# A change to a kernel

A Trainium2 kernel in raw Bass. Each change is traced through the code before it is run; then its result is given, and at the end why.

## The inputs

From the reference program:

~~~python
D_MODEL = 1024
BATCH = 1
SEQ = 256
DEPTH = 2
MEM_LEN = 256
N_MIXERS = 2
N_LAYERS_A = (DEPTH + 1) // 2
N_LAYERS_B = DEPTH // 2
MEM_HEADS = 4
MEM_HEAD_DIM = 128
MEM_W = MEM_HEADS * MEM_HEAD_DIM
CHUNK = 128
A_WIDTH = D_MODEL
A_GROUPS = 8
A_GROUP_DIM = A_WIDTH // A_GROUPS
MLA_HEADS = 8
Q_LORA = 512
KV_LORA = 256
NOPE_DIM = 128
ROPE_DIM = 64
V_DIM = 128
QK_DIM = NOPE_DIM + ROPE_DIM
ROPE_BASE = 10000.0
Q_BLOCK = 128
N_GROUPS = 4
EXPERTS_PER_GROUP = 8
N_EXPERTS = N_GROUPS * EXPERTS_PER_GROUP
TOP_K = 2
EXPERT_FF = 256
TOKEN_BLOCK = 2048
EPS = 1e-6
N_A_LAYERS = (DEPTH + 1) // 2
N_B_LAYERS = DEPTH // 2
HEAD_DIM = 64
ATTN_SCALE = HEAD_DIM ** -0.5
A_DILATED = ((128, 1), (512, 4), (2048, 16))
A_N_GROUPS = 3
A_HEADS_PER_GROUP = D_MODEL // HEAD_DIM
A_HEADS = A_N_GROUPS * A_HEADS_PER_GROUP
A_GROUP_WIDTH = A_HEADS_PER_GROUP * HEAD_DIM
A_IN_COLS = A_N_GROUPS * 3 * A_GROUP_WIDTH
B_HEADS = D_MODEL // HEAD_DIM
B_WIDTH = B_HEADS * HEAD_DIM
def setup_inputs(seed=0):
    out = dict(first_inputs(seed))
    for name, value in second_inputs(seed + 1).items():
        if name != "x":
            out[name + "_2"] = value
    return out
def setup_inputs(seed=0):
    import zlib
    import numpy as np
    out = dict(_drawn_inputs(seed))
    spreads = {}
    factors = {'mem_norm_g': 3.932,
     'mem_qn_g': 2.844,
     'mem_kn_g': 4.848,
     'b_q_norm_g': 5.319,
     'b_kv_norm_g': 2.891,
     'b_qn_g': 3.58,
     'b_kn_g': 3.843,
     'moe_b_group': 5.043,
     'moe_b_expert': 4.476,
     'b_ada_2': 2.771,
     'norm_mix_2': 8.0,
     'norm_ffn_2': 3.989,
     'rel_bias_2': 4.653,
     'a_q_norm_2': 8.0,
     'a_k_norm_2': 8.0,
     'b_f_bias_2': 41.877,
     'b_q_norm_2': 8.0,
     'b_k_norm_2': 8.0,
     'router_group_b_2': 8.0,
     'router_expert_b_2': 8.0}
    for name, (base, spread) in spreads.items():
        noise = np.random.default_rng([zlib.crc32(name.encode()), seed]).standard_normal(out[name].shape)
        drawn = base * np.exp(spread * noise) if base else spread * noise
        out[name] = __import__('jax').numpy.asarray(drawn.astype(out[name].dtype))
    for name, factor in factors.items():
        out[name] = (out[name] * factor).astype(out[name].dtype)
    return out
~~~

## The kernel

This version passes the check below. Parts that the changes do not touch are left out, as marked.

~~~python
from contextlib import ExitStack
import numpy as np
import concourse.bass as bass
from concourse import mybir
F32 = mybir.dt.float32
F32R = mybir.dt.float32r
I32 = mybir.dt.int32
U32 = mybir.dt.uint32
BF16 = mybir.dt.bfloat16
ALU = mybir.AluOpType
ACT = mybir.ActivationFunctionType
X = mybir.AxisListType.X
P = 128
T = 256
TT = T // P
# ... lines 16 to 21 left out
FF = 256
PIECE = 2048
BANK = 512
S2 = 2 * T
# ... lines 26 to 32 stand in the diff
        self.base = 0
    def at(self, n):
        return self.sem, self.base + n
    def passed(self, n):
        self.base += n
# ... lines 38 to 73 left out
        self.sem, self.n = sem, 0
# ... lines 75 to 79 left out
    out, at = [], 0
# ... lines 81 to 85 left out
def build(nc, A, out, stop=99):
    ctx = ExitStack()
    with ctx:
# ... lines 89 to 96 left out
        def sbuf(stack, name, shape, dt=F32):
            uniq[0] += 1
            return stack.enter_context(nc.sbuf_tensor(f"{name}_{uniq[0]}", shape, dt))
# ... lines 100 to 106 left out
        PS = ctx.enter_context(nc.psum_tensor("PS", [P, 8, BANK], F32))
# ... lines 108 to 114 left out
        def expert_pieces(n, aside):
            def gate_up(e):
                return [(e, 0), (e + 1, 0), (e, 1), (e + 1, 1)]
            order = gate_up(0)
            for e in range(0, n, 2):
                if e + 2 < n:
                    order += gate_up(e + 2)
# ... lines 122 to 141 left out
        c_moe0 = experts("moe0", 32, ASIDE[0])
# ... lines 143 to 146 left out
        c_moe1 = experts("moe1", 32, ASIDE[1])
        c_ain2 = weight("a_w_in_2", 8, [512] * 18)
        c_aout2 = weight_amid("a_w_out_2", 8, [512] * 2, [1, 0], 2)
        c_moe2 = experts("moe2", 16, ASIDE[2])
        c_bin2 = weight("b_w_in_2", 8, [512] * 3 + [16] + [512] * 3)
        c_bout2 = weight_amid("b_w_out_2", 8, [512] * 2, [1, 0], 2)
        c_moe3 = experts("moe3", 16, ASIDE[3])
# ... lines 154 to 171 left out
        zero = sbuf(ctx, "zero", [P, BANK], BF16)
# ... lines 173 to 271 left out
        def rms_rows_passed():
            for s, n in ((sq_ready, 1), (ms_ready, 1), (rt_ready, 1), (xn_ready, TT)):
                s.passed(n)
# ... lines 275 to 277 left out
        def norm_to_T(src, gain, shift, dst, keep=None, normed=False):
            with ExitStack() as st:
# ... lines 280 to 284 left out
                def _(act):
                    if not normed:
                        on_act(act)
                    for b in (0, 1):
                        act.wait_ge(*xt_ready.at(b + 1))
                        for k in (2 * b, 2 * b + 1):
                            nc.scalar.activation(dst[:, k, :], PS[:, b, (k % 2) * T:(k % 2 + 1) * T], ACT.Identity,
                                                 scale=gain[:, k:k + 1],
# ... lines 293 to 317 left out
            xt_ready.passed(4)
# ... lines 319 to 328 left out
        def modulation(l, n, halves):
            lo, hi = n
            dlink(nc.vector.tensor_tensor(mod[:, l, lo:hi], ada_out[:, 48 * l + lo:48 * l + hi], col("b_ada_2", hi - lo, 48 * l + lo), ALU.add))
            for w in halves:
                at, name = ((8, "norm_mix_2"), (32, "norm_ffn_2"))[w]
                nc.vector.scalar_tensor_tensor(mod_gain[:, l, w, :], mod[:, l, at:at + 8], 1.0, col(name, 8, 8 * l), ALU.add, ALU.mult)
        def project_rows(srcT, k, first, widths, evac, cut=BANK, ada=None, after=None, aside=None, router=None, gate=None, ada_last=0, shift=None):
# ... lines 336 to 352 left out
            with nc.Block() as block:
# ... lines 354 to 366 left out
                def _(pe):
                    if aside:
                        aside["tensor"](pe)
                    if gate is not None:
                        for j in range(KT):
                            last = nc.tensor.matmul(PS[:, 6 + j // 4, (j % 4) * P:(j % 4 + 1) * P],
                                                    gate[:, j:j + 1].to_broadcast([P, P]), ident[:], start=True, stop=True)
# ... lines 374 to 409 left out
                def _(dve):
                    nonlocal after
                    done = 0
                    if gate is not None:
# ... lines 414 to 417 left out
                    for i, (c, t, o, n, b) in enumerate(units):
# ... lines 419 to 431 left out
                        if i % 2 == 1 or evac.only == "dve":
# ... lines 433 to 436 left out
                            elif sum(ada):
# ... lines 438 to 474 left out
        def project_heads(srcT, first, jobs, aside=None):
            turns = [i for i, job in enumerate(jobs) if job["hd"]]
            with ExitStack() as st:
# ... lines 478 to 494 left out
                def _(pe):
                    def turn(q):
                        pe.wait_ge(*normed.at(q + 1))
                        if q >= 2:
                            pe.wait_ge(*taken_a.at(q - 1))
                            pe.wait_ge(*taken_b.at(q - 1))
                        for b in range(2):
                            for i in range(4):
                                k, t = 2 * b + i // 2, i % 2
                                last = nc.tensor.transpose(PS[:, 4 + 2 * (q % 2) + b, i * P:(i + 1) * P],
                                                           z[:, q % 2, t, k * P:(k + 1) * P], ident[:])
                            last.then_inc(turned.sem, 1)
# ... lines 507 to 586 left out
        def project_heads_split(srcT, first, jobs, splits=3, rows=None, norm=None, side=None, load_last=None):
            turns = [i for i, job in enumerate(jobs) if job["hd"]]
            with ExitStack() as st:
# ... lines 590 to 622 left out
                def _(pe):
                    def turn(q):
                        pe.wait_ge(*normed.at(q + 1))
                        if q >= 2:
                            pe.wait_ge(*taken_a.at(q - 1))
                            pe.wait_ge(*taken_b.at(q - 1))
                        for b in range(2):
                            for i in range(4):
                                k, t = 2 * b + i // 2, i % 2
                                last = nc.tensor.transpose(PS[:, 4 + 2 * (q % 2) + b, i * P:(i + 1) * P],
                                                           z[:, q % 2, t, k * P:(k + 1) * P], ident[:])
                            last.then_inc(turned.sem, 1)
# ... lines 635 to 719 left out
                def _(dve):
                    def low(i, ks):
                        if i >= len(jobs):
                            return
                        if ks[0] == 0:
                            dve.wait_ge(*stream.landed(chunk(i)))
                        w = stream.view(chunk(i), KT)
                        for k in ks:
                            dve.wait_ge(*w_high.at(KT * i + k + 1))
                            nc.vector.tensor_tensor(wk[:, (KT * i + k) % splits, 1, :], w[:, k, :], wk[:, (KT * i + k) % splits, 0, :].bitcast(F32),
                                                    ALU.subtract).then_inc(w_low.sem, 1)
                        if ks[-1] == KT - 1:
                            dve.wait_ge(*w_low.at(KT * i + KT))
                            nc.vector.sem_inc(chunk_used, 1)
# ... lines 734 to 744 left out
                    for i, job in enumerate(jobs):
# ... lines 746 to 758 left out
                        low(i + 1, range(splits + 2, splits + 3))
# ... lines 760 to 763 left out
                        low(i + 1, range(splits + 3, KT))
                        low(i + 2, range(0, splits))
# ... lines 766 to 772 left out
            for s, k in ((h_even, KT // 2), (h_odd, KT // 2), (h_low, KT), (xt_ready, 4 if norm is not None else 0)):
                s.passed(k)
            for s in (w_high, w_low, w_used):
                s.passed(KT * len(jobs))
            for s, k in ((copied, len(jobs)), (turned, 2 * len(turns)), (squared, len(turns)),
                         (mean_ready, len(turns)), (root_ready, len(turns)), (normed, len(turns)), (taken_a, len(turns)), (taken_b, len(turns))):
                s.passed(k)
        def rows_to_T(jobs):
            moved, taken = sig("t_ready"), sig("t_taken")
            banks = [jobs[i:i + 4] for i in range(0, len(jobs), 4)]
            with nc.Block() as block:
                @block.tensor
                def _(pe):
                    for b, group in enumerate(banks):
                        if b >= 8:
                            pe.wait_ge(*taken.at(b - 7))
                        for i, (src, dst, scale) in enumerate(group):
# ... lines 790 to 792 left out
                def empty(eng, b):
                    for i, (src, dst, scale) in enumerate(banks[b]):
                        n = src.shape[1]
                        ps = PS[0:n, b % 8, i * P:(i + 1) * P]
                        if eng is nc.scalar:
                            if scale is None:
                                last = nc.scalar.copy(dst, ps)
                            else:
                                last = nc.scalar.activation(dst, ps, ACT.Copy, scale=scale)
                        elif scale is None:
                            last = nc.vector.tensor_copy(dst, ps)
                        else:
                            last = nc.vector.tensor_scalar(dst, ps, scale, None, ALU.mult)
# ... lines 806 to 819 left out
            moved.passed(len(banks))
            taken.passed(len(banks))
        def attention(heads, causal, key_bias=None, key_loaded=None, row_scale=None):
# ... lines 823 to 829 left out
            with ExitStack() as st:
# ... lines 831 to 838 left out
                def _(pe):
# ... lines 840 to 854 left out
                    def turn(i):
                        pe.wait_ge(*probs_ready.at(i + 1))
                        if i >= 1:
                            pe.wait_ge(*pT_ready.at(i))
                        for y in range(2):
                            for b, (kt, t) in enumerate(blocks):
                                last = nc.tensor.transpose(PS[:, 4 + y, b * P:(b + 1) * P],
                                                           p[:, i % 3, y, at[t] + kt * P:at[t] + (kt + 1) * P], ident[:])
                        last.then_inc(pT_moved.sem, 1)
# ... lines 864 to 880 left out
                    for i in range(n + 3):
                        if i < n:
                            scores(i)
                        if 2 <= i <= n + 1:
                            turn(i - 2)
# ... lines 886 to 923 left out
                def _(act):
                    for i in range(n + 2):
# ... lines 926 to 931 left out
                        if i < n:
# ... lines 933 to 935 left out
                            for t in range(TT):
                                for y in range(2):
                                    dst = p[:, i % 3, y, at[t]:at[t] + width[t]]
                                    src = PS[:, 2 * (i % 2) + y, at[t]:at[t] + width[t]] if key_bias is None else dst
                                    scale = -1.0 if key_bias is not None else 1.0 if row_scale is None else row_scale[:, t, 2 * i + y:2 * i + y + 1]
                                    last = nc.scalar.activation(dst, src, ACT.Exp, scale=scale,
                                                                bias=mx[:, i % 3, 0 if row_scale is None else 3, t, y:y + 1], accum_out=mx[:, i % 3, 1, t, y:y + 1])
                            last.then_inc(exp_ready.sem, 1)
            for s, k in ((scores_ready, n), (max_ready, n), (exp_ready, n), (probs_ready, n), (pT_moved, n), (pT_ready, n),
                         (out_ready, n), (out_taken, n)):
                s.passed(k)
        def dilated_attention(heads, bias, bias_load):
            n = len(heads) // 2
            with ExitStack() as st:
# ... lines 950 to 973 left out
                def _(pe):
# ... lines 975 to 991 left out
                    def turn(i, j):
                        t, y, kt = PIECES[j]
                        c = 6 * i + j
                        if j == 0:
                            pe.wait_ge(*probs_ready[0].at(i + 1))
                            if i >= 1:
                                pe.wait_ge(*out_taken.at(i))
                        if j == 2:
                            pe.wait_ge(*probs_ready[1].at(i + 1))
                        if c >= 2:
                            pe.wait_ge(*pT_ready.at(c - 1))
                        for s in range(3):
                            last = nc.tensor.transpose(PS[:, 6 + c % 2, s * P:(s + 1) * P], logits(i, t, y)[:, s, kt * P:(kt + 1) * P], ident[:])
                        last.then_inc(pT_moved.sem, 1)
# ... lines 1006 to 1015 left out
                    for i in range(n + 1):
                        if i:
                            turn(i - 1, 0)
                            turn(i - 1, 1)
                        if i < n:
                            scores1(i, 0, (0, 1))
                        if i:
                            turn(i - 1, 2)
                            turn(i - 1, 3)
# ... lines 1025 to 1027 left out
                        if i:
                            turn(i - 1, 4)
                            turn(i - 1, 5)
# ... lines 1031 to 1037 left out
                def _(dve):
# ... lines 1039 to 1041 left out
                    def scale(i, t):
# ... lines 1043 to 1053 left out
                    for i in range(n + 1):
                        if i < n:
                            scale(i, 0)
# ... lines 1057 to 1064 left out
                        if i < n:
                            scale(i, 1)
                @block.scalar
                def _(act):
                    def exp(i, t):
                        for y in range(2):
                            act.wait_ge(*logits_ready[t].at(2 * i + y + 1))
                            last = nc.scalar.activation(logits(i, t, y), logits(i, t, y), ACT.Exp, scale=-1.0,
# ... lines 1073 to 1089 left out
            for t in range(TT):
                for s, k in ((scores_ready, (n, 2 * n)[t]), (logits_ready, 2 * n), (exp_ready, n), (probs_ready, n)):
                    s[t].passed(k)
            for s, k in ((pT_moved, 6 * n), (pT_ready, 6 * n), (out_ready, n), (out_taken, n)):
                s.passed(k)
            for b in bias_loaded:
                b.passed(3 * 16 * n)
        def add_rows(gate):
            def evac(eng, c, n, t, ps):
                r = x[:, t, c:c + n]
                if gate is not None:
                    dlink(nc.vector.tensor_tensor(ps, ps, gate[:, c:c + n], ALU.mult))
# ... lines 1102 to 1105 left out
        def far_from_here(name, at, back, program):
            dense_programs[name].append((at, back, nc.cur_bb, [(s, s.base) for s in names.values()], program))
        def place_dense_programs(name, eng):
            for n, (at, back, ahead_of_branch, bases, program) in enumerate(dense_programs[name]):
# ... lines 1110 to 1116 left out
                if n + 1 < len(dense_programs[name]) or back[0] == "r":
                    ENGINES[name].br(back)
        ENGINES = {"tensor": nc.tensor, "scalar": nc.scalar, "vector": nc.vector, "gpsimd": nc.gpsimd}
        def moe(m, first, E, gain, shift, gate, then):
# ... lines 1121 to 1123 left out
            NP = E // 2
            XB = ((0, 1, 2, 3), (4, 5, 6, 7))
            wr, br = router_weights(m)
            with ExitStack() as st:
# ... lines 1128 to 1134 left out
                slot_of = sbuf(st, "slot_of", [P, NP])
# ... lines 1136 to 1149 left out
                hr = sbuf(st, "hidden_rows", [P, 2, 2, FF])
# ... lines 1151 to 1154 left out
                back = sbuf(st, "back", [P, 2, P], F32R)
                slot_w = sbuf(st, "slot_w", [P, 2, 1])
                aside = ASIDE[m]
                first_down = sbuf(st, "first_down", [P, 2, PIECE])
                aside_at = [first_down[:, 0, :], first_down[:, 1, :], hT[:].rearrange("p k t -> p (k t)"), mem_kv[:]][0:aside]
# ... lines 1160 to 1168 stand in the diff
                hid = flat[:, 2048:3072].rearrange("p (b f t) -> p b f t", b=2, f=2)
                cb = flat[:, 3072:4096].rearrange("p (j t) -> p j t", j=4)
                combT = flat[0:E, 4096:4096 + T]
# ... lines 1172 to 1189 left out
                down_ready, picked_ready, back_ready, slot_w_ready = sig("down_ready"), sig("picked_ready"), sig("back_ready"), sig("slot_w_ready")
                y_high, y_low, combined, y_ready = sig("y_high"), sig("y_low"), sig("y_combined"), sig("y_ready")
                y_gated, rows_gated = sig("y_gated"), sig("rows_gated")
# ... lines 1193 to 1217 left out
                def _(sp):
# ... lines 1219 to 1224 left out
                    if then == "store":
                        for n in range(2 * TT):
                            c, t = n // TT, n % TT
                            sp.wait_ge(*x_added.at(n + 1))
                            nc.sync.dma_start(out[:, t, c * BANK:(c + 1) * BANK], x[:, t, c * BANK:(c + 1) * BANK]).then_inc(out_stored.sem, 16)
                        sp.wait_ge(*out_stored.at(16 * 2 * TT))
                @block.gpsimd
                def _(pool):
                    def padded(t):
                        return xsT[:].rearrange("p k t s -> p k (t s)")[:, :, t * HALF:S2 + 2 * HALF]
                    def first_windows(starts):
                        pool.wait_ge(*tail_zeroed.at(1))
                        for h in range(2):
                            ks = slice(4 * h, 4 * h + 4)
# ... lines 1239 to 1264 left out
                    for i in range(1, NP):
# ... lines 1266 to 1277 left out
                def _(pe):
# ... lines 1279 to 1292 left out
                    if gate is not None:
                        for k in range(KT):
                            last = nc.tensor.matmul(PS[:, 6 + k // 4, (k % 4) * P:(k % 4 + 1) * P],
                                                    gate[:, k:k + 1].to_broadcast([P, P]), ident[:], start=True, stop=True)
                        last.then_inc(gate_made.sem, 1)
                    keep_busy(3, 18 if gate is None else 3)
# ... lines 1299 to 1303 left out
                    for h in range(2):
                        for t in range(TT):
# ... lines 1306 to 1308 left out
                            elif t == 1 and gate is not None:
# ... lines 1310 to 1316 left out
                    def rows_by_half(bank, columns):
                        for j, column in enumerate(columns):
                            for t in range(TT):
                                last = nc.tensor.matmul(PS[t * WIN:(t + 1) * WIN, bank, j * P:(j + 1) * P],
                                                        sc[:, column, t:t + 1].to_broadcast([P, WIN]), ident[:], start=True, stop=True)
# ... lines 1322 to 1341 left out
                    def down_all(e):
# ... lines 1343 to 1345 left out
                        for f2 in range(2):
                            for t in range(TT):
                                for c in range(2):
                                    last = nc.tensor.matmul(PS[:, 2 * t + c, :], hid[:, e % 2, f2, t * P:(t + 1) * P],
                                                            wd[:, f2, c * BANK:(c + 1) * BANK], start=False,
                                                            stop=e == E - 1 and f2 == 1, skip_group_check=True)
                        last.then_inc(dense_down.sem, 1)
                    def gate_up(i, half_of_k):
                        for y in range(2):
                            pe.wait_ge(*stream.landed(piece(2 * i + y, half_of_k)))
                        if i == 0 and half_of_k == 1:
                            pe.wait_ge(*win_ready.at(8))
                        if half_of_k == 0:
                            pe.wait_ge(*win_ready.at(4 * (i + 1) + (4 if i else 0)))
                            if i >= 2:
                                pe.wait_ge(*turn_taken.at(i - 1))
                        for k in range(4 * half_of_k, 4 * half_of_k + 4):
                            for q in range(4):
                                lanes = slice(q * HALF, (q + 1) * HALF)
                                last = nc.tensor.matmul(PS[lanes, 4 + i % 2, :].rearrange("p (g f) -> p g f", g=2),
                                                        xf[:, i % 2, k, lanes], gate_up_weights(2 * i + q % 2, k),
                                                        start=k == 0, stop=k == KT - 1)
                        last.then_inc((half_ready, z_ready)[half_of_k].sem, 1)
                    def turn(i):
                        pe.wait_ge(*hid_ready.at(i + 1))
# ... lines 1371 to 1383 stand in the diff
                                    last = nc.tensor.matmul(PS[lanes, 6 + c, :], hs[:, i % 2, f2, lanes],
                                                            down_weights(2 * i + q % 2)[:, f2, c * BANK:(c + 1) * BANK], start=f2 == 0, stop=f2 == 1)
                            last.then_inc(down_ready.sem, 1)
                    def combine(i):
                        if i == 0:
                            pe.wait_ge(*rank_rows_taken.at(1))
# ... lines 1390 to 1395 stand in the diff
                                    lanes = slice(t * WIN, (t + 1) * WIN)
                                    last = nc.tensor.matmul(PS[:, 2 * t + c, :], back[lanes, i % 2, :], yk(i, h, c)[lanes],
                                                            start=i == 0 and h == 0, stop=i == NP - 1 and h == 1, skip_group_check=True)
                            if i == NP - 1:
                                last.then_inc(y_ready.sem, 1)
                            elif c == 1:
                                last.then_inc(combined.sem, 1)
                    pe.wait_ge(*table_ready.at(1))
                    def every_token(pe):
# ... lines 1405 to 1423 left out
                        for b in range(4):
                            pe.wait_ge(*xt_taken.at(4 + b + 1))
                            nc.tensor.matmul(PS[:, b, :], zero[:, 0:P], zero[:], start=True, stop=False, skip_group_check=True)
# ... lines 1427 to 1433 left out
                        nc.tensor.sem_inc(half_ready.sem, NP)
                        nc.tensor.sem_inc(z_ready.sem, NP)
                        nc.tensor.sem_inc(turned.sem, NP)
                        nc.tensor.sem_inc(down_ready.sem, 2 * NP)
                        nc.tensor.sem_inc(combined.sem, NP - 1)
                        pe.wait_ge(*dense_down.at(E))
                        nc.tensor.sem_inc(y_ready.sem, 2)
                    far_from_here("tensor", f"many_{m}", block.end_bb, every_token)
                    nc.tensor.br_cond(fits(nc.tensor) > 0, on_true=f"few_{m}", on_false=f"many_{m}")
                    nc.switch_bb(f"few_{m}")
# ... lines 1444 to 1461 stand in the diff
                    nc.tensor.sem_inc(gate_ready.sem, E)
                    nc.tensor.sem_inc(rs_rows.sem, 1)
                    nc.tensor.sem_inc(ct_ready.sem, 1)
# ... lines 1465 to 1469 left out
                def _(act):
# ... lines 1471 to 1476 left out
                    for t in range(TT):
                        nc.scalar.activation(xn_split[:, 0, t], x[:, t, :], ACT.Copy, scale=rs[:, t:t + 1]).then_inc(xn_high.sem, 1)
                    if gate is not None:
# ... lines 1480 to 1485 left out
                    for h in range(2):
                        for t in range(TT):
                            b = 2 * h
                            act.wait_ge(*xs_ready.at(4 * h + 2 * t + 1))
                            for k in (2 * b, 2 * b + 1):
                                last = nc.scalar.activation(xsT[:, k, t, 0:T], PS[:, XB[t][b], (k % 2) * T:(k % 2 + 1) * T], ACT.Identity,
                                                            scale=gain[:, k:k + 1], bias=shift[:, k:k + 1] if shift is not None else 0.0)
# ... lines 1493 to 1499 left out
                    def every_token(act):
                        take_ranks_and_weights(act)
                        act.wait_ge(*ct_ready.at(1))
                        nc.scalar.copy(combT, PS[0:E, 4, 0:T]).then_inc(ct_sb.sem, 1)
                        for e in range(E):
                            act.wait_ge(*gate_ready.at(e + 1))
                            if e >= 2:
                                act.wait_ge(*hid_ready.at(e - 1))
                            nc.scalar.activation(sg[:, e % 2, :], PS[:, 4 + e % 2, :], ACT.Silu).then_inc(silu_ready.sem, 1)
                        nc.scalar.sem_inc(y_high.sem, 2 * NP)
                    far_from_here("scalar", f"every_silu_{m}", f"rejoin_act_{m}", every_token)
                    before_branch = nc.cur_bb
                    nc.scalar.br_cond(fits(nc.scalar) > 0, on_true=f"silu_{m}", on_false=f"every_silu_{m}")
                    nc.switch_bb(f"silu_{m}", parent=before_branch)
                    def high(i):
                        for c in range(2):
                            act.wait_ge(*down_ready.at(2 * i + c + 1))
                            if c == 1 and 2 * i + 1 >= aside:
                                nc.scalar.sem_inc(chunk_used, 2 if 2 * i >= aside else 1)
                            if c == 0:
# ... lines 1520 to 1526 stand in the diff
                                nc.scalar.copy(yk(i, 0, c), gated[:, c, :]).then_inc(y_high.sem, 1)
                    nc.scalar.sem_inc(ct_sb.sem, 1)
                    nc.scalar.activation(stat[:, 2, 30:31], ones_f[:, 0:1], ACT.Silu)
                    take_ranks_and_weights(act)
                    for i in range(NP):
# ... lines 1532 to 1535 left out
                        nc.scalar.activation(hr[:, i % 2, 0, :], PS[:, 4 + i % 2, 0:FF], ACT.Silu).then_inc(silu_ready.sem, 1)
                        if i:
                            high(i - 1)
                    high(NP - 1)
                    nc.scalar.sem_inc(silu_ready.sem, E - NP)
# ... lines 1541 to 1544 left out
                    if then == "norm":
                        for n in range(2 * TT):
                            c, t = n // TT, n % TT
                            act.wait_ge(*x_added.at(n + 1))
                            nc.scalar.activation(junk[:, 0:BANK], x[:, t, c * BANK:(c + 1) * BANK], ACT.Square, accum_out=stat[:, 0, n:n + 1]).then_inc(sq_ready.sem, 1)
# ... lines 1550 to 1553 left out
                        nc.scalar.activation(x_normed[:, 1, :], x[:, 1, :], ACT.Copy, scale=rs[:, 1:2])
# ... lines 1555 to 1558 left out
                def _(dve):
# ... lines 1560 to 1651 left out
                    for q in range(4):
                        lanes = slice(q * HALF, (q + 1) * HALF)
                        of = slice(q // 2 * E + q % 2, (q // 2 + 1) * E, 2)
                        nc.vector.tensor_scalar(w2[lanes, 0, 0:NP], tot[lanes, 0, of], col("lane")[lanes], None, ALU.is_gt).then_inc(lanes_ready.sem, 1)
                    for q in range(4):
                        lanes = slice(q * HALF, (q + 1) * HALF)
                        of = slice(q // 2 * E + q % 2, (q // 2 + 1) * E, 2)
                        dve.wait_ge(*lanes_ready.at(q + 1))
                        nc.vector.scalar_tensor_tensor(slot_of[lanes], tot[lanes, 1, of], col("lane_next")[lanes], w2[lanes, 0, 0:NP], ALU.add, ALU.mult).then_inc(lanes_ready.sem, 1)
                    dve.wait_ge(*table_ready.at(1))
                    def every_token(dve):
# ... lines 1663 to 1691 left out
                        dve.wait_ge(*dense_down.at(E))
                        nc.vector.sem_inc(chunk_used, 3 * E - aside - dense_used(E - 3))
                        nc.vector.sem_inc(turn_taken.sem, NP)
                        nc.vector.sem_inc(picked_ready.sem, NP)
                        nc.vector.sem_inc(back_ready.sem, NP)
                        nc.vector.sem_inc(slot_w_ready.sem, NP)
                        nc.vector.sem_inc(y_low.sem, 2 * NP)
                        if gate is not None:
                            nc.vector.sem_inc(y_gated.sem, 2 * NP)
                            for t in range(TT):
                                ps = PS[:, 2 * t:2 * t + 2, :].rearrange("p b n -> p (b n)")
                                nc.vector.tensor_tensor(ps, ps, grow[:], ALU.mult).then_inc(rows_gated.sem, 1)
                    far_from_here("vector", f"every_product_{m}", f"rejoin_dve_{m}", every_token)
# ... lines 1705 to 1707 left out
                    def hidden(i):
                        dve.wait_ge(*silu_ready.at(i + 1))
                        nc.vector.tensor_tensor(hr[:, i % 2, 1, :], PS[:, 4 + i % 2, FF:2 * FF], hr[:, i % 2, 0, :], ALU.mult).then_inc(hid_ready.sem, 1)
                    def take_turned(i):
                        dve.wait_ge(*turned.at(i + 1))
                        nc.vector.tensor_copy(hs[:, i % 2].rearrange("p f s -> p (f s)"), PS[:, 4 + i % 2, 0:FF]).then_inc(turn_taken.sem, 1)
                    def slots(i):
                        if i == 0:
                            dve.wait_ge(*lanes_ready.at(8))
                            dve.wait_ge(*rank_rows_taken.at(1))
                            dve.wait_ge(*weight_rows_taken.at(1))
                        nc.vector.tensor_scalar(picked[:], ranks, slot_of[:, i:i + 1], None, ALU.is_equal).then_inc(picked_ready.sem, 1)
                        dve.wait_ge(*picked_ready.at(i + 1))
                        nc.vector.tensor_tensor_reduce(weighed[:], picked[:], weights, 1.0, 0.0, ALU.mult, ALU.add,
                                                       slot_w[:, i % 2, :]).then_inc(slot_w_ready.sem, 1)
                        if i >= 2:
                            dve.wait_ge(*combined.at(i - 1))
                        nc.vector.tensor_tensor(back[:, i % 2, :], picked[:, 0:P], picked[:, P:2 * P], ALU.add).then_inc(back_ready.sem, 1)
                    def gate_rows(i, c):
                        if gate is None:
                            return
                        dve.wait_ge(*down_ready.at(2 * i + c + 1))
                        dve.wait_ge(*slot_w_ready.at(i + 1))
                        nc.vector.scalar_tensor_tensor(gated[:, c, :], PS[:, 6 + c, :], slot_w[:, i % 2, :], grow[:, c * BANK:(c + 1) * BANK],
                                                       ALU.mult, ALU.mult).then_inc(y_gated.sem, 1)
                    def low(i, c):
                        dve.wait_ge(*y_high.at(2 * i + c + 1))
                        high = yk(i, 0, c).bitcast(F32)
                        if gate is None:
                            nc.vector.scalar_tensor_tensor(yk(i, 1, c), PS[:, 6 + c, :], slot_w[:, i % 2, :], high,
                                                           ALU.mult, ALU.subtract).then_inc(y_low.sem, 1)
# ... lines 1739 to 1762 stand in the diff
                    nc.vector.sem_inc(c_ready.sem, 1)
                    nc.vector.sem_inc(comb_parts.sem, 2)
                    nc.vector.sem_inc(up_taken.sem, E)
# ... lines 1766 to 1770 left out
                    if gate is not None:
                        dve.wait_ge(*rows_gated.at(TT))
                    for c in range(2):
                        dve.wait_ge(*y_ready.at(c + 1))
                        for t in range(TT):
                            r = x[:, t, c * BANK:(c + 1) * BANK]
# ... lines 1777 to 1788 left out
                        nc.vector.br(block.end_bb)
                        place_dense_programs("vector", dve)
                for s in (gate_ready, up_ready, silu_ready, hid_ready, up_taken, dense_down):
                    s.passed(E)
                for s in (half_ready, z_ready, turned, turn_taken, picked_ready, back_ready, slot_w_ready):
                    s.passed(NP)
                for s in (down_ready, y_high, y_low):
                    s.passed(2 * NP)
                win_ready.passed(4 * NP + 4)
                norms = 2 if then == "norm" else 1
                for s, k in ((xt_ready, 8), (xt_taken, 8), (sq_ready, TT + (2 * TT if then == "norm" else 0)), (ms_ready, norms), (rt_ready, norms),
                             (rs_ready, norms), (xn_high, TT), (xn_low, TT), (gate_made, gate is not None), (gate_taken, gate is not None),
                             (r_ready, 1), (c_ready, 1), (comb_parts, 2), (rank_made, 1), (rank_rows, 1), (exp_in, 2), (exp_out, 2), (picks_ready, 1),
                             (rank_ready, 1), (gather_ready, TT), (xs_ready, KT), (xs_taken_act, KT // 2), (xs_taken_dve, KT // 2),
                             (weight_made, 1), (weight_rows, 1), (weight_rows_taken, 1), (rank_rows_taken, 1), (offsets_made, 1), (windows_known, 1), (table_ready, 1), (tail_zeroed, 1), (lanes_ready, 8), (rs_rows, 1), (h_scaled, KT), (h_shifted, KT),
                             (ct_ready, 1), (ct_sb, 1), (c_stored, 16), (y_ready, 2), (x_added, 2 * TT), (combined, NP - 1), (y_gated, 2 * NP if gate is not None else 0), (rows_gated, TT if gate is not None else 0), (down_loaded, 16 * aside), (out_stored, 16 * 2 * TT if then == "store" else 0)):
                    s.passed(int(k))
                for s in cb_loaded:
                    s.passed(16 * (E // 4))
# ... lines 1808 to 1846 left out
        def memory_keys():
            with ExitStack() as st:
# ... lines 1849 to 1855 left out
                MEM, ROWS, KEY = slice(0, 2), slice(2, 4), slice(16, 24)
# ... lines 1857 to 1903 left out
                def _(act):
# ... lines 1905 to 1912 left out
                    for b in range(2):
                        act.wait_ge(*turned.at(b + 1))
                        for k in (2 * b, 2 * b + 1):
                            nc.scalar.activation(hT[:, k, :], PS[:, b, (k % 2) * T:(k % 2 + 1) * T], ACT.Copy, scale=gain[:, k:k + 1]).then_inc(taken_act.sem, 1)
# ... lines 1917 to 1925 left out
                    for t in range(TT):
# ... lines 1927 to 1929 left out
                        last = nc.scalar.activation(z[:, t, :], PS[:, 4 + t, :], ACT.Copy, scale=stat[:, 3, t:t + 1])
# ... lines 1931 to 1937 left out
                    nc.scalar.activation(mv[:, 0, :], PS[:, 6, :], ACT.Copy, scale=stat[:, 3, 0:1])
# ... lines 1939 to 1942 left out
                    nc.scalar.activation(mv[:, 1, :], PS[:, 7, :], ACT.Copy, scale=stat[:, 3, 1:2])
                    gain = col("norm1_g", 8, 0)
                    for b in range(2):
                        act.wait_ge(*x_turned.at(b + 1))
                        for k in (2 * b, 2 * b + 1):
                            nc.scalar.activation(hT[:, k, :], PS[:, X_BANKS[b], (k % 2) * T:(k % 2 + 1) * T], ACT.Copy, scale=gain[:, k:k + 1])
# ... lines 1949 to 1980 left out
            for s, n in ((turned, 4), (taken_act, 5), (taken_dve, 5), (summed, 2), (meant, 2), (rooted, 2), (factor, 2), (product, 4), (copied, 1), (squared, 1),
                         (key_mean, 1), (key_root, 1), (normed, 1), (x_normed0, TT), (keys_turned, 2), (x_turned, 4)):
                s.passed(n)
        memory_keys()
        start.close()
        class MemoryPart:
# ... lines 1987 to 2000 left out
            def passed(self):
                for s in (self.q_ready, self.q_taken, self.squared, self.scores_ready, self.bias_ready, self.exp_ready, self.probs_ready,
                          self.turned, self.pT_ready, self.out_ready, self.out_taken):
                    s.passed(2)
                for s in (self.sums_ready, self.mean_ready, self.root_ready, self.factor_ready):
                    s.passed(1)
# ... lines 2007 to 2047 left out
            def act_queries(self, act, i):
                act.wait_ge(*self.q_ready.at(i + 1))
                ps = PS[:, 4 + i, :].rearrange("p (h t) -> p h t", h=2)
                nc.scalar.activation(self.qT[:, 2 * i:2 * i + 2, :], ps, ACT.Copy, scale=mem_gain[:, self.layer, 1:2]).then_inc(self.q_taken.sem, 1)
# ... lines 2052 to 2055 left out
            def act_exp(self, act, i):
                act.wait_ge(*self.bias_ready.at(i + 1))
                for y in range(2):
                    for t in range(TT):
                        last = nc.scalar.activation(self.p[:, i, y, t * T:(t + 1) * T], self.banks(i)[:, y, t * T:(t + 1) * T], ACT.Exp,
                                                    scale=self.f[:, 2, 2 * i + y, t:t + 1], bias=self.mx[:, i, 1, y, t:t + 1],
# ... lines 2062 to 2104 left out
        if stop >= 1:
            with ExitStack() as st:
# ... lines 2107 to 2133 left out
                def _(pe):
                    def gate(i):
# ... lines 2136 to 2154 left out
                    gate(0)
                    gate(1)
                    memory.pe_sums(pe)
                    gate(2)
                    memory.pe_scores(pe, 0)
                    memory.pe_scores(pe, 1)
                    gate(3)
# ... lines 2162 to 2187 left out
                def _(act):
                    def gate(i):
# ... lines 2190 to 2193 left out
                    for c in range(2):
                        for t in range(TT):
                            act.wait_ge(*v_ready.at(2 * c + t + 1))
                            nc.scalar.activation(v[:, t, c * BANK:(c + 1) * BANK], PS[:, 2 * c + t, :], ACT.Gelu).then_inc(v_taken.sem, 1)
# ... lines 2198 to 2203 left out
                    gate(0)
                    gate(1)
# ... lines 2206 to 2284 left out
        if stop >= 3:
            with ExitStack() as st:
# ... lines 2287 to 2293 left out
                with ExitStack() as s2:
# ... lines 2295 to 2329 left out
                    def _(pe):
# ... lines 2331 to 2379 left out
                        def turn(first, rows, per_bank):
                            for b in range(per_bank):
                                begin(first + b)
                                for j in range(2):
                                    for t in range(TT):
                                        last = nc.tensor.transpose(bank(first + b)[:, (2 * j + t) * P:(2 * j + t + 1) * P], rows(2 * b + j, t), ident[:])
                                last.then_inc(unit_ready.sem, 1)
# ... lines 2387 to 2415 left out
                    def _(act):
# ... lines 2417 to 2421 left out
                        def take_q(t):
                            for o in range(3):
                                n = Q + 3 * t + o
                                act.wait_ge(*unit_ready.at(n + 1))
                                nc.scalar.copy(q[:, t].rearrange("p h d -> p (h d)")[:, o * BANK:(o + 1) * BANK], bank(n)).then_inc(taken_act.sem, 1)
# ... lines 2427 to 2441 left out
                        for n in range(Z, ZT):
# ... lines 2443 to 2445 left out
                            nc.scalar.activation(z[:, t, 512 * c:512 * c + w], bank(n)[:, 0:w], ACT.Copy, scale=rs[:, t:t + 1]).then_inc(taken_act.sem, 1)
# ... lines 2447 to 2478 left out
                        for n in range(QN, 33):
                            if by_act[n]:
                                act.wait_ge(*unit_ready.at(n + 1))
                                if n < QR:
                                    nc.scalar.activation(columns_of(n), bank(n), ACT.Copy, scale=qg[:, 1:2]).then_inc(taken_act.sem, 1)
# ... lines 2484 to 2637 left out
        if stop >= 8:
            with ExitStack() as st:
# ... lines 2640 to 2650 left out
                class ForgetSums:
# ... lines 2652 to 2655 left out
                    def passed(self):
                        for s, k in ((self.made, 1), (self.magnitude, 1), (self.log, 1), (self.sums, 1), (self.stored, 16)):
                            s.passed(k)
# ... lines 2659 to 2704 left out
def kernel(**inputs):
# ... lines 2706 to 2710 left out
        parts, at = [], 0
# ... lines 2712 to 2738 left out
    for m in range(4):
# ... lines 2740 to 2742 left out
        E = wg.shape[0]
# ... lines 2744 to 2768 left out
    col_at, at = {}, 0
# ... lines 2770 to 2797 left out
~~~

## The check

Each version is built for the chip and then run in the instruction-level simulator with its race detector on. The run must end, and the outputs must be finite and agree with the reference within bounds. A version can fail by a data race, a semaphore race, a deadlock, NaN or inf, wrong values, a read of memory that it has not written, or a refusal by the build. The simulator fills memory that was never written with NaN and refuses most reads of bytes that still belong to an earlier tile.

## Change 1, to the kernel above

~~~diff
--- before.py
+++ after.py
@@ -26,7 +26,7 @@
 HALF = 32
 WIN = 2 * HALF
 LIMIT = HALF
-ASIDE = (3, 4, 2, 2)
+ASIDE = (3, 4, 3, 3)
 class Signal:
     def __init__(self, sem):
         self.sem = sem
@@ -1160,9 +1160,10 @@
                 h_again = spare[:, 2 * T:2 * T + KT * T].rearrange("p (k t) -> p k t", k=KT)
                 down_loaded = sig("first_down_loaded")
                 rs = stat[:, 3, 0:TT]
+                gated = sbuf(st, "gated_rows", [P, 2, BANK]) if gate is not None else None
+                last_rows = gated[:, 1, :] if gate is not None else hr[:, NP % 2].rearrange("p j f -> p (j f)")
                 def yk(i, part, c):
                     return xn_split[:, i % 2, part, c * BANK:(c + 1) * BANK]
-                gated = sbuf(st, "gated_rows", [P, 2, BANK]) if gate is not None else None
                 flat = xsT[:].rearrange("p k t s -> p (k t s)")
                 sg = flat[:, 0:1024].rearrange("p (b n) -> p b n", b=2)
                 up = flat[:, 1024:2048].rearrange("p (b n) -> p b n", b=2)
@@ -1371,13 +1372,13 @@
                         for f2 in range(2):
                             last = nc.tensor.transpose(PS[:, 4 + i % 2, f2 * P:(f2 + 1) * P], hr[:, i % 2, 1, f2 * P:(f2 + 1) * P], ident[:])
                         last.then_inc(turned.sem, 1)
-                    def down(i):
+                    def down(i, halves=(0, 1)):
                         for y in range(2):
                             pe.wait_ge(*down_landed(2 * i + y))
                         pe.wait_ge(*turn_taken.at(i + 1))
-                        for c in range(2):
+                        for c in halves:
                             if i:
-                                pe.wait_ge(*y_low.at(2 * (i - 1) + c + 1))
+                                pe.wait_ge(*(y_low if gate is None else y_gated).at(2 * (i - 1) + c + 1))
                             for f2 in range(2):
                                 for q in range(4):
                                     lanes = slice(q * HALF, (q + 1) * HALF)
@@ -1390,6 +1391,14 @@
                             pe.wait_ge(*weight_rows_taken.at(1))
                         pe.wait_ge(*back_ready.at(i + 1))
                         for c in range(2):
+                            if i == NP - 1 and c == 1:
+                                pe.wait_ge(*(y_high if gate is None else y_gated).at(2 * NP))
+                                for t in range(TT):
+                                    lanes = slice(t * WIN, (t + 1) * WIN)
+                                    last = nc.tensor.matmul(PS[:, 2 * t + c, :], back[lanes, i % 2, :].bitcast(F32), last_rows[lanes],
+                                                            start=False, stop=True, skip_group_check=True)
+                                last.then_inc(y_ready.sem, 1)
+                                continue
                             pe.wait_ge(*y_low.at(2 * i + c + 1))
                             for h in range(2):
                                 for t in range(TT):
@@ -1444,18 +1453,20 @@
                     gate_up(0, 0)
                     ranks_and_weights()
                     gate_up(0, 1)
-                    for i in range(NP):
-                        if i + 1 < NP:
-                            gate_up(i + 1, 0)
+                    for i in range(NP - 1):
+                        gate_up(i + 1, 0)
                         turn(i)
-                        if i + 1 < NP:
-                            if i:
-                                combine(i - 1)
-                            gate_up(i + 1, 1)
+                        if i:
+                            combine(i - 1)
+                        gate_up(i + 1, 1)
+                        if i + 2 < NP:
                             down(i)
                         else:
-                            down(i)
-                            combine(i - 1)
+                            down(i, (0,))
+                            turn(i + 1)
+                            down(i, (1,))
+                    down(NP - 1)
+                    combine(NP - 2)
                     combine(NP - 1)
                     nc.tensor.sem_inc(dense_down.sem, E)
                     nc.tensor.sem_inc(up_ready.sem, E)
@@ -1520,7 +1531,12 @@
                                 act.wait_ge(*slot_w_ready.at(i + 1))
                                 if i >= 2:
                                     act.wait_ge(*combined.at(i - 1))
-                            if gate is None:
+                            if i == NP - 1 and c == 1:
+                                if gate is None:
+                                    nc.scalar.activation(last_rows, PS[:, 6 + c, :], ACT.Copy, scale=slot_w[:, i % 2, :]).then_inc(y_high.sem, 1)
+                                else:
+                                    nc.scalar.sem_inc(y_high.sem, 1)
+                            elif gate is None:
                                 nc.scalar.activation(yk(i, 0, c), PS[:, 6 + c, :], ACT.Copy, scale=slot_w[:, i % 2, :]).then_inc(y_high.sem, 1)
                             else:
                                 act.wait_ge(*y_gated.at(2 * i + c + 1))
@@ -1739,24 +1755,26 @@
                         else:
                             nc.vector.tensor_tensor(yk(i, 1, c), gated[:, c, :], high, ALU.subtract).then_inc(y_low.sem, 1)
                     slots(0)
-                    for i in range(NP):
+                    for i in range(NP - 1):
                         if i:
                             gate_rows(i - 1, 0)
                         hidden(i)
                         if i:
                             gate_rows(i - 1, 1)
                             low(i - 1, 0)
-                        if i and i + 1 < NP:
                             low(i - 1, 1)
                         take_turned(i)
-                        if i + 1 == NP:
-                            low(i - 1, 1)
-                        else:
-                            slots(i + 1)
+                        slots(i + 1)
+                    hidden(NP - 1)
+                    gate_rows(NP - 2, 0)
+                    take_turned(NP - 1)
+                    low(NP - 2, 0)
+                    gate_rows(NP - 2, 1)
+                    low(NP - 2, 1)
                     gate_rows(NP - 1, 0)
                     low(NP - 1, 0)
                     gate_rows(NP - 1, 1)
-                    low(NP - 1, 1)
+                    nc.vector.sem_inc(y_low.sem, 1)
                     if gate is not None:
                         nc.vector.sem_inc(rows_gated.sem, TT)
                     nc.vector.sem_inc(hid_ready.sem, E - NP)
~~~

### Trace

1. The diff, hunk by hunk.
 - `ASIDE` 2 → 3 for m=2 and 3: a third early down piece goes to `hT[:]` viewed as 2048 columns.
 - `gated` is allocated earlier. `last_rows` is `gated[:, 1, :]`, or `hr[:, NP % 2]` viewed as 512 columns.
 - `down` takes `halves`. With a gate it waits on `y_gated` rather than `y_low` before rewriting PSUM bank 6+c.
 - `combine(NP-1)`, c=1: one fp32 matmul per t from `last_rows` into bank 2t+1, waiting on `y_high` or `y_gated` at 2·NP.
 - PE order at the tail: `down(NP-2)` is split around `turn(NP-1)`.
 - Act `high(NP-1)`, c=1: it writes `last_rows`, or only does `sem_inc(y_high.sem, 1)`.
 - DVE tail: reordered, and `low(NP-1, 1)` becomes `nc.vector.sem_inc(y_low.sem, 1)`.

2. ASIDE. `hT` holds KT·T = 8·256 = 2048 columns, equal to PIECE, and m=0 already uses three pieces. The Act count at aside=3: i=1 gives 2i+1=3 ≥ 3 and 2i=2 < 3, so 1; from i=2 it gives 2. That is 1 + 2(NP-2) = 2NP-3 = E-3 pieces, which fits. The wait before the load into `hT` is left out, so no finding can rest on it.

3. Names and space. `hr` is made above `last_rows`; `gated` has the same shape as before, so nothing grows. NP is 16 or 8, so `hr[:, 0]` is [P, 2, 256], or 512 columns. Every name has a definition before its use.

4. Is `hr[:, 0]` free when Act writes it (no gate)? Its last occupant is pair NP-2: `hidden(NP-2)` reads and writes it, and `turn(NP-2)` reads it. Act first waits `down_ready.at(2 * i + c + 1)` = 2NP, posted by `down(NP-1)`, which is later in PE order than `turn(NP-2)`. The Trainium skill's TensorE page says matmuls start and complete in program order. Pair NP-1 uses `hr[:, 1]`. That closes the overwrite.

5. The new matmul. `back[lanes, i % 2, :].bitcast(F32)` is [64, 128] and `last_rows[lanes]` is [64, 512], both fp32 in SBUF on the same partitions. The outputs are one bank each: 1 for t=0, 3 for t=1, so different row tiles write different banks. Only c changes relative to the earlier pass, and `start=False` adds onto the sum begun at i=0. In value, `gated` already carries `slot_w` and `grow`, and the ungated Act write carries `slot_w`; a full fp32 row replaces the high and low parts.

6. Is bank 6+c free at the `y_gated` wait? With a gate, only `gate_rows` reads PS[:, 6 + c]; Act and `low` read `gated`. `y_gated` is attached to that read, so the earlier release is sound.

7. Could the tail deadlock? With NP=16:
 - PE: gate_up(15,0), turn(14), combine(13), gate_up(15,1), down(14, c0), turn(15), down(14, c1), down(15), combine(14), combine(15).
 - DVE trip i=14: gate_rows(13,0), hidden(14), gate_rows(13,1), low(13,0), low(13,1), take_turned(14), slots(15). `slots(15)` waits `combined.at(14)`, posted by combine(13), which needs only low(13,1).
 - Then hidden(15) needs silu 15, after gate_up(15,1). `turn(15)` needs hidden(15). gate_rows(14,0) needs down(14, c0), already issued. take_turned(15) needs turn(15). gate_rows(14,1) needs down(14, c1), which follows turn(15).
 - Act does silu(15) and then high(14); high(14) c=1 waits for down(14, c1), or for y_gated from DVE, both reachable.
 - down(15) waits turn_taken 16 and the (14, c) releases. No cycle is present. The first trip, i=0, still does hidden, take_turned, slots(1); a middle trip i=5 is unchanged in order.

8. `turn(15)` writes bank 5, columns 0:256, after `hid_ready` 16. Hidden(15) read columns 256:512 of that bank after the silu read of 0:256, so no reader is left. take_turned(15) writes `hs[:, 1]`, last read by down(13), earlier on PE than turn(15). This one holds.

9. Reuse of `gated[:, 1, :]`: gate_rows(7,1) overwrites the rows of (6,1). Act's copy of those has finished, since low(6,1) waited `y_high` at 14, and low(6,1) precedes it on the DVE queue. The overwrite is ordered after Act's copy.

10. The bare increment on DVE. Does anything order it after `low(NP-1, 0)`? Ungated tail as issued: `low(NP-1, 0)` whose instruction carries `.then_inc(y_low.sem, 1)`; `gate_rows(NP-1, 1)`, which returns at once; then `nc.vector.sem_inc(y_low.sem, 1)`. The Trainium skill's PSUM page says a semaphore instruction runs on the sequencer, which waits only for earlier instructions to be dispatched, so its increment can land before they complete. With NP=16, `y_low` stands at 30 while low(15,0) streams 512 columns. PE in combine(15), c=0 waits `y_low.at(31)`. Either the bare increment or low(15,0)'s completion can make 31. If the bare one does, PE reads `yk(15, 1, 0)` half written. No DVE wait stands between the two.

11. Is this the kernel's usual form? In `project_heads_split`, a bare `sem_inc(chunk_used, 1)` comes after `dve.wait_ge(*w_low.at(KT * i + KT))`, a wait on the engine's own last results. In `every_token`, the bulk increments follow `dve.wait_ge(*dense_down.at(E))`. Bare `silu_ready` at the Act tail follows high(NP-1), whose `down_ready` wait already implies hidden(NP-1) consumed silu NP. Those are ordered with their waits; the new one is not. The suspicion stands.

12. Act has the same shape with a gate, where NP=8: `copy(yk(7, 0, 0), ...).then_inc(y_high.sem, 1)`, then a wait on `down_ready` 16, then `nc.scalar.sem_inc(y_high.sem, 1)`. `down_ready` 16 comes from PE and says nothing of the copy. DVE's low(7,0) waits `y_high` at 15, so two increments can meet it too. The gated DVE tail puts gate_rows(7,1) in between, with waits on `down_ready` and `slot_w_ready`; neither covers low(7,0).

13. Weighing. Buffers, banks, values and wait order hold. The fault is the unguarded increments: `y_low` in every MoE, ungated first, and `y_high` in gated ones. The stale read of `yk` would follow from the same cause, but the ambiguous wait is what is met first. The forecast is a semaphore race; the remaining doubt is whether the simulator lets the bare increment run ahead of the engine's earlier work.

Verdict before the run: it fails with a semaphore race (chance of passing: 25 in 100).

### Result

The version failed with a semaphore race.

~~~text
SemaphoreRace: DVE (I-3963) increments semaphore 217:y_low from 31 to 32 and is not ordered after PE (I-3365)'s wait for it >= 30, which can be met by DVE (I-3960) (incremented it to 30) and also by this update: on hardware the wait may pass after either.
~~~

## Trying a fix

Step 10 found this: the bare `y_low` increment is I-3963, 31 to 32. The message's wait is `combine(14)`, c=1, for 30, with I-3960 as `low(14, 1)`. A wait for the queue's own results must precede it; step 12's gated `y_high` increment needs the same.

~~~diff
--- before.py
+++ after.py
@@ -1536,4 +1536,5 @@
                                     nc.scalar.activation(last_rows, PS[:, 6 + c, :], ACT.Copy, scale=slot_w[:, i % 2, :]).then_inc(y_high.sem, 1)
                                 else:
+                                    act.wait_ge(*y_high.at(2 * NP - 1))
                                     nc.scalar.sem_inc(y_high.sem, 1)
                             elif gate is None:
@@ -1775,4 +1776,5 @@
                     low(NP - 1, 0)
                     gate_rows(NP - 1, 1)
+                    dve.wait_ge(*y_low.at(2 * NP - 1))
                     nc.vector.sem_inc(y_low.sem, 1)
                     if gate is not None:
~~~

At 31 on `y_low`, both `low(14, 1)` and `low(15, 0)` have completed, so the bare increment follows everything that the waits for 30 and 31 count. The Act wait does the same for `y_high`. Each engine waits for work it has already issued, so no cycle arises and no count changes. The remaining risk is a second fault hidden so far, most likely around the third early piece in `hT`, whose load wait is not printed. Chance of passing: 84 in 100.

The patched version passed the check.

The pass confirms that the `y_low` message is gone and that the check finds no other fault behind it; the version was not run on a chip. The patch cures the fault and keeps the change. The `y_high` wait was never tested alone. The try's "The message's wait is `combine(14)`, c=1" is not settled: without a gate, down(15), c=1 also waits for 30.

## Why change 1 failed

For a wait for at least a count, another increment is safe when it is ordered after the wait, or after the increments that the wait counted. The message reports that the bare increment misses the first half; with no wait for the engine's own results before it, it misses the second half too. `low(NP - 1, 1)` met the rule before the change: its increment was attached to its completion, after a wait for `y_high` 32.

A chip could be harmed (not run): the Trainium skill's PSUM page ties bare increments to dispatch only.

The trace in hindsight. The forecast was right. Step 10 decided it, and it holds: `nc.vector.sem_inc(y_low.sem, 1)` has no DVE wait after `low(NP - 1, 0)` for that engine's own results. It worked through the wait for 31 in combine(15); the message names a wait for 30, endangered by the same increment, which step 10 did not reach.

Step 12 named a second bare increment, `nc.scalar.sem_inc(y_high.sem, 1)`. The message does not test it, and the patched version guards both at once, so the pass does not show that the check would have refused the second.

Step 2 left the load into `hT` open because its wait is left out; the patched version keeps `ASIDE` as changed and passes. Step 13's doubt, whether the checker lets the bare increment stand in for earlier work, is settled: it does.

To carry over. When a producing instruction is replaced by a bare semaphore increment to keep a count, check for every lower wait on that semaphore whether the bare increment is ordered after it or after the increments it counts; otherwise wait for the engine's own last result first, or lower the count on both branches and in `passed`.
